# A change to a kernel

A Trainium2 kernel in Tile for eight cores. Each change is traced through the code before it is run; then its result is given, and at the end why.

## The inputs

From the reference program:

~~~python
D_MODEL = 1024
BATCH = 1
SEQ = 1024
DEPTH = 1
CHUNK = 64
Q_BLOCK = 128
HEAD_DIM = 64
DA_HEADS = 4
DA_VDIM = 2 * HEAD_DIM
DA_QK_WIDTH = DA_HEADS * 2 * HEAD_DIM
DA_WIDTH = DA_HEADS * DA_VDIM
SB_HEADS = 8
SB_WIDTH = SB_HEADS * HEAD_DIM
MIX_WIDTH = DA_WIDTH + SB_WIDTH
IN_WIDTH = 2 * DA_QK_WIDTH + DA_WIDTH + 3 * SB_WIDTH
ROPE_THETA = 500000.0
ROPE_DIM = HEAD_DIM // 4
PEER_HEADS = 8
PEER_QDIM = 256
PEER_HALF = PEER_QDIM // 2
N_KEYS = 128
N_EXPERTS = N_KEYS * N_KEYS
PEER_TOPK = 16
PEER_TOKEN_BLOCK = 128
EPS = 1e-6
kernel_name = "hybrid_diffattn_stickbreaking_peer"
_drawn_inputs = setup_float32
def setup_float32(seed: int = 0) -> dict:
    key = jax.random.key(0)
    ks = jax.random.split(key, 12)
    f32 = jnp.float32
    nrm = lambda k, shp, sc: jax.random.normal(k, shp, f32) * sc
    return {
        "x": nrm(ks[0], (BATCH, SEQ, D_MODEL), 1.0),
        "norm1_g": 1.0 + nrm(ks[1], (DEPTH, D_MODEL), 0.02),
        "w_in": nrm(ks[2], (DEPTH, D_MODEL, IN_WIDTH), D_MODEL ** -0.5),
        "da_qk_norm_g": 1.0 + nrm(ks[3], (DEPTH, 2, HEAD_DIM), 0.02),
        "da_lambda": nrm(ks[4], (DEPTH, 4, HEAD_DIM), 0.1),
        "da_subln_g": 1.0 + nrm(ks[5], (DEPTH, DA_VDIM), 0.02),
        "w_out": nrm(ks[6], (DEPTH, MIX_WIDTH, D_MODEL), MIX_WIDTH ** -0.5),
        "norm2_g": 1.0 + nrm(ks[7], (DEPTH, D_MODEL), 0.02),
        "peer_wq": nrm(ks[8], (DEPTH, D_MODEL, PEER_HEADS * PEER_QDIM), D_MODEL ** -0.5),
        "peer_keys": nrm(ks[9], (DEPTH, PEER_HEADS, 2, N_KEYS, PEER_HALF), PEER_HALF ** -0.5),
        "peer_u": nrm(ks[10], (DEPTH, N_EXPERTS, D_MODEL), D_MODEL ** -0.5),
        "peer_v": nrm(ks[11], (DEPTH, N_EXPERTS, D_MODEL), PEER_HEADS ** -0.5),
    }
def setup_float32(seed=0):
    import zlib
    import numpy as np
    out = dict(_drawn_inputs(seed))
    spreads = {}
    factors = {'da_lambda': 126.824, 'da_subln_g': 2.898, 'norm2_g': 4.259}
    for name, (base, spread) in spreads.items():
        noise = np.random.default_rng([zlib.crc32(name.encode()), seed]).standard_normal(out[name].shape)
        drawn = base * np.exp(spread * noise) if base else spread * noise
        out[name] = __import__('jax').numpy.asarray(drawn.astype(out[name].dtype))
    for name, factor in factors.items():
        out[name] = (out[name] * factor).astype(out[name].dtype)
    return out
def setup_inputs():
    return {k: jnp.asarray(v).astype(jnp.bfloat16) for k, v in setup_float32(0).items()}
~~~

## The kernel

This version passes the check below.

~~~python
import math
from contextlib import ExitStack
import ml_dtypes
import numpy as np
from concourse import bass, mybir
from concourse.kernels.custom_comms.mesh import (
    tile_mesh_allgather_device,
    tile_mesh_alltoall_device,
    tile_mesh_reducescatter_device,
)
BF = mybir.dt.bfloat16
F32 = mybir.dt.float32
U32 = mybir.dt.uint32
I32 = mybir.dt.int32
AF = mybir.ActivationFunctionType
OP = mybir.AluOpType
AX = mybir.AxisListType
GROUPS = [list(range(8))]
EPS = 1e-6
NEG = -1e30
def input_shard_spec():
    ax = ("core_a", "core_b", "hbm")
    return {
        "peer_u": (None, ax, None),
        "peer_v": (None, ax, None),
    }
def _consts():
    p = np.arange(128)
    parts = {}
    parts["ident"] = np.eye(128)
    blk = p // 64
    parts["bones"] = (blk[:, None] == blk[None, :]) / 64.0
    rot = np.zeros((128, 128))
    for base in (0, 64):
        for d in range(8):
            rot[base + d + 8, base + d] = -1.0
            rot[base + d, base + d + 8] = 1.0
    parts["rot"] = rot
    parts["msb"] = np.where(p[:, None] >= p[None, :], NEG, 0.0)
    parts["mdq"] = np.where(blk[None, :] > blk[:, None], NEG, 0.0)
    parts["mdk"] = np.where(blk[:, None] > blk[None, :], NEG, 0.0)
    parts["negtri"] = -(p[:, None] >= p[None, :]).astype(np.float32)
    parts["negones"] = -np.ones((128, 128))
    sl, cur = {}, 0
    for k, v in parts.items():
        sl[k] = (cur, cur + v.shape[1])
        cur += v.shape[1]
    data = np.concatenate([v.astype(np.float32) for v in parts.values()], axis=1).astype(ml_dtypes.bfloat16)
    pos = np.arange(1024, dtype=np.float32)
    inv = (1.0 / (500000.0 ** (np.arange(0, 16, 2, dtype=np.float32) / 16))).astype(np.float32)
    ang = pos[None, :] * inv[:, None]
    cs = np.zeros((16, 2, 1024), np.float32)
    for half in (0, 8):
        cs[half : half + 8, 0] = np.cos(ang)
        cs[half : half + 8, 1] = np.sin(ang)
    off = [0, 16, 32, 40] + [48 + 4 * i for i in range(12)]
    rows = np.repeat(p, 16)
    return data, sl, cs, rows.astype(np.float32).astype(ml_dtypes.bfloat16), off
def kernel(tc, ins, outs):
    nc = tc.nc
    out = outs[0]
    x = ins["x"][0]
    w_in = ins["w_in"][0]
    pu = ins["peer_u"][0]
    pv = ins["peer_v"][0]
    cdata, csl, csdata, rowdata, offs = _consts()
    cdram = nc.inline_tensor(cdata, name="kconsts")
    csdram = nc.inline_tensor(csdata, name="krope")
    rowdram = nc.inline_tensor(rowdata, name="krows")
    hdram = nc.dram_tensor("hres_scratch", [128, 1024], F32)
    ncc = cdata.shape[1]
    sy, sc, ve, te, gp = nc.sync, nc.scalar, nc.vector, nc.tensor, nc.gpsimd
    pid = nc.sync.partition_id()
    with ExitStack() as st:
        pers = st.enter_context(tc.sbuf_pool(name="pers", bufs=1))
        cst = pers.tile([128, ncc], BF, name="cst")
        def C(name, lo=0, hi=None):
            a, b = csl[name]
            return cst[:, a + lo : (b if hi is None else a + hi)]
        uT = pers.tile([128, 8, 2048], BF, name="uT")
        wq = pers.tile([128, 8, 2048], BF, name="wq", tag="wqv")
        keysT = pers.tile([128, 1, 2048], BF, name="keysT")
        xn2T = pers.tile([128, 8, 128], BF, name="xn2T")
        hres = pers.tile([128, 1024], F32, name="hres")
        small = pers.tile([128, 64], F32, name="small")
        irep = pers.tile([128, 128, 16], BF, name="irep")
        epsb = pers.tile([128, 1], F32, name="epsb")
        ve.memset(epsb[:], EPS)
        sc.preload_act_table_set("natural_log_exp_and_others")
        with tc.sbuf_pool(name="att", bufs=1) as att, tc.sbuf_pool(name="att2", bufs=2) as att2, tc.psum_pool(name="psa", bufs=2) as psp:
            def ps2(dt=F32, n=1024):
                return psp.tile([128, n], dt, name="ps", tag="ps")
            def ps1(dt=F32, n=512):
                return psp.tile([128, n], dt, name="po", tag="po", bufs=4)
            def pst():
                return psp.tile([128, 512], BF, name="pt", tag="ps")
            g1 = att.tile([128, 8], BF, name="g1")
            gqk = att.tile([128, 1], BF, name="gqk")
            wS = att.tile([128, 8, 448], BF, name="wS")
            xT = att.tile([128, 8, 1024], BF, name="xT", tag="xa")
            lpt = att.tile([128, 256], BF, name="lpt")
            subg = att.tile([128, 128], BF, name="subg")
            g2row = att.tile([128, 1024], BF, name="g2row")
            onesd = att.tile([128, 128], BF, name="onesd")
            wrm = att.tile([128, 512], BF, name="wrm")
            csT = att.tile([128, 2, 1024], F32, name="csT", tag="t_cs")
            xown = att.tile([128, 1024], BF, name="xown")
            wo = att.tile([128, 8, 1024], BF, name="wo")
            a2r = att.tile([128, 8, 192], BF, name="a2r")
            ve.memset(onesd[:], 1.0 / 1024)
            ve.memset(wrm[:], 0.0)
            gp.memset(csT[:, 0, :], 1.0)
            gp.memset(csT[:, 1, :], 0.0)
            cols = [
                (128, 64, 1536 + pid * 64),
                (192, 64, 2048 + pid * 64),
                (0, 64, pid * 64),
                (64, 64, 512 + pid * 64),
                (256, 64, 2560 + pid * 64),
                (320, 128, 1024 + (pid // 2) * 128),
            ]
            with nc.allow_non_contiguous_dma(reason="tiny vectors"):
                sc.dma_start(out=g1[:], in_=ins["norm1_g"][0].rearrange("(c p) -> p c", p=128))
                sc.dma_start(out=gqk[:], in_=ins["da_qk_norm_g"][0].rearrange("a d -> (a d)").unsqueeze(1))
            def load_w(o, n, s):
                sy.dma_start(
                    out=wS[:, :, o : o + n],
                    in_=w_in[:, bass.ds(s, n)].rearrange("(c p) n -> p c n", p=128),
                )
            for o, n, s in cols[:4]:
                load_w(o, n, s)
            for t in range(0, 1024, 512):
                sy.dma_start_transpose(out=xT[:, :, t : t + 512], in_=x[t : t + 512, :])
            sy.dma_start(out=cst[:], in_=cdram[:, :])
            for o, n, s in cols[4:]:
                load_w(o, n, s)
            for o in (0, 64):
                sy.dma_start(out=csT[o : o + 16], in_=csdram[:, :, :])
            sy.dma_start(out=lpt[:], in_=ins["da_lambda"][0].rearrange("a d -> (a d)").partition_broadcast(128))
            sy.dma_start(out=subg[:], in_=ins["da_subln_g"][0].partition_broadcast(128))
            sy.dma_start(out=g2row[:], in_=ins["norm2_g"][0].partition_broadcast(128))
            sy.dma_start_transpose(out=keysT[:], in_=ins["peer_keys"][0].rearrange("h c n d -> (h c n) d"))
            for eb in range(4):
                sy.dma_start_transpose(out=uT[:, :, eb * 512 : eb * 512 + 512], in_=pu[eb * 512 : eb * 512 + 512, :])
            sy.dma_start(out=wo[:], in_=ins["w_out"][0].rearrange("(c p) n -> p c n", p=128))
            sy.dma_start(out=xown[:], in_=x[bass.ds(pid * 128, 128), :])
            wqv = ins["peer_wq"][0].rearrange("(c p) n -> p c n", p=128)
            for grp in range(2):
                sy.dma_start(out=wq[:, :, grp * 1024 : grp * 1024 + 1024], in_=wqv[:, :, grp * 1024 : grp * 1024 + 1024])
            sy.dma_start(out=irep[:].rearrange("p a b -> p (a b)"), in_=rowdram[:].partition_broadcast(128))
            def warm(n):
                pw = ps1()
                for k in range(n):
                    ins_ = te.matmul(pw[:], lhsT=wrm[:, 0:128], rhs=wrm[:], start=True, stop=True)
                    tc.keep_in_program_order(ins_)
            warm(30)
            def fold(eng, lo, hi):
                for c in range(8):
                    eng.tensor_scalar(out=wS[:, c, lo:hi], in0=wS[:, c, lo:hi], scalar1=g1[:, c : c + 1], scalar2=None, op0=OP.mult)
            def chunks(lo):
                r = []
                while lo < 1024:
                    hi = min(1024, (lo // 512 + 1) * 512)
                    r.append((lo, hi))
                    lo = hi
                return r
            def mm(o, l, r, start, stop):
                te.matmul(o, lhsT=l, rhs=r, start=start, stop=stop, skip_group_check=True)
            rbc = att.tile([128, 1024], F32, name="rbc", tag="t_rbc")
            rT = att.tile([128, 8], F32, name="rT")
            qkb = att.tile([128, 2, 1024], BF, name="qkb", tag="t_x")
            qa = att.tile([128, 1024], BF, name="qa")
            ka = att.tile([128, 1024], BF, name="ka")
            gqf = att.tile([128, 1], F32, name="gqf")
            rotg = att.tile([128, 128], BF, name="rotg")
            vAB = att.tile([128, 8, 196], BF, name="vAB")
            a2s = att.tile([128, 8, 192], BF, name="a2s")
            racc = att.tile([128, 1024], BF, name="racc", tag="t_racc")
            nmb = att.tile([128, 8], BF, name="nmb")
            rz = att.tile([128, 8], F32, name="rz")
            toff = [sum(1024 - 128 * bb for bb in range(b)) for b in range(8)]
            tri_n = toff[7] + 128
            def tv(t, b, lo, hi):
                return t[:, toff[b] + lo - b * 128 : toff[b] + hi - b * 128]
            spT = att.tile([128, tri_n], BF, name="spT")
            aT = att.tile([128, tri_n], BF, name="aT")
            qb, kb = qkb[:, 0, :], qkb[:, 1, :]
            gp.memset(qkb[0:64], 0.0)
            gp.memset(qa[64:128, :], 0.0)
            gp.memset(ka[64:128, :], 0.0)
            gp.memset(ka[64:65, :], 1.0)
            gp.memset(vAB[:, :, 192:193], 1.0)
            half = [slice(0, 512), slice(512, 1024)]
            def squares(hf):
                sq = []
                for c2 in range(4):
                    q = att2.tile([128, 2, 512], BF, name=f"sq{c2 % 2}")
                    xs = xT[:, 2 * c2 : 2 * c2 + 2, half[hf]]
                    if c2 % 2 == 0:
                        ve.tensor_mul(out=q[:], in0=xs, in1=xs)
                    else:
                        sc.activation(q[:], xs, AF.Square)
                    sq.append(q)
                return sq
            def stats(hf, sq):
                pss = ps1()
                for k in range(2):
                    ve.tensor_add(out=sq[2 * k][:], in0=sq[2 * k][:], in1=sq[2 * k + 1][:])
                    for c in range(2):
                        te.matmul(pss[:], lhsT=onesd[:], rhs=sq[2 * k][:, c, :], start=k == 0 and c == 0, stop=k == 1 and c == 1)
                return pss
            def stats_out(hf, pss):
                lnr = att2.tile([128, 512], F32, name="lnr")
                sc.activation(lnr[:], pss[:], AF.Ln, bias=epsb[:])
                sc.activation(rbc[:, half[hf]], lnr[:], AF.Exp, scale=-0.5)
            def project(hf, o, pa):
                for c in range(8):
                    te.matmul(pa[:, o * 512 : o * 512 + 512], lhsT=wS[:, c, o * 128 : o * 128 + 128], rhs=xT[:, c, half[hf]], start=c == 0, stop=c == 7)
            def scale_rows(hf, pa):
                ts = half[hf]
                qkr = att2.tile([128, 512], F32, name="qkr")
                ve.tensor_mul(out=qkr[:], in0=pa[:, 0:512], in1=rbc[:, ts])
                qnb = att2.tile([128, 512], BF, name="qnb", tag="sqn")
                sc.copy(qnb[:], qkr[:])
                sqq = att2.tile([128, 512], BF, name="sqq", tag="sqn")
                sc.activation(sqq[:], qkr[:], AF.Square)
                t1 = att2.tile([128, 512], F32, name="t1")
                sc.activation(t1[:], qkr[:], AF.Copy, scale=gqf[:])
                gp.tensor_mul(out=t1[:], in0=t1[:], in1=csT[:, 0, ts])
                return qnb, sqq, t1
            def sb_rows(hf, pa):
                ts = half[hf]
                ve.scalar_tensor_tensor(out=qkb[64:128, 0, ts], in0=pa[0:64, 512:1024], scalar=0.125, in1=rbc[0:64, ts], op0=OP.mult, op1=OP.mult)
                ve.tensor_mul(out=qkb[64:128, 1, ts], in0=pa[64:128, 512:1024], in1=rbc[64:128, ts])
            def head_mm(qnb, sqq):
                pr, pq = ps1(), ps1()
                te.matmul(pr[:], lhsT=rotg[:], rhs=qnb[:], start=True, stop=True)
                te.matmul(pq[:], lhsT=C("bones"), rhs=sqq[:], start=True, stop=True)
                return pr, pq
            def head_rn(pq):
                rn = att2.tile([128, 512], F32, name="rn", tag="lnr")
                sc.activation(rn[:], pq[:], AF.Ln, bias=epsb[:])
                sc.activation(rn[:], rn[:], AF.Exp, scale=-0.5)
                return rn
            def rope(hf, pr, t1):
                t2 = att2.tile([128, 512], F32, name="t2", bufs=1)
                ve.tensor_mul(out=t2[:], in0=pr[:], in1=csT[:, 1, half[hf]])
                ve.tensor_add(out=t1[:], in0=t1[:], in1=t2[:])
            def qk_out(hf, t1, rn):
                ve.tensor_mul(out=qa[0:64, half[hf]], in0=t1[0:64], in1=rn[0:64])
                ve.tensor_mul(out=ka[0:64, half[hf]], in0=t1[64:128], in1=rn[64:128])
            def token_rms(hf):
                dg = att2.tile([128, 4, 128], F32, name="dg", tag="qkr")
                gp.tensor_mul(out=dg[:], in0=rbc[:, half[hf]].rearrange("p (b f) -> p b f", b=4), in1=C("ident").unsqueeze(1).to_broadcast([128, 4, 128]))
                ve.reduce_sum(out=rT[:, hf * 4 : hf * 4 + 4], in_=dg[:], axis=AX.X)
            units = [(6, 7), (4, 5), (3,), (2,), (1,), (0,)]
            def span(u):
                if u == (6, 7):
                    return ps1(), {6: -768, 7: -640}, 0
                if u == (4, 5):
                    return ps2(), {4: -512, 5: -128}, 0
                return ps2(), {u[0]: 0}, u[0] * 128
            def unit_out(t, u, p, p0):
                n = sum(1024 - b * 128 for b in u)
                return t[:, toff[u[0]] : toff[u[0]] + n], p[:, p0 : p0 + n]
            def softplus(u):
                pz, z0, p0 = span(u)
                for b in u:
                    for lo, hi in chunks(b * 128):
                        dg = lo == b * 128
                        o = z0[b]
                        mm(pz[:, lo + o : hi + o], kb[:, b * 128 : b * 128 + 128], qb[:, lo:hi], True, not dg)
                        if dg:
                            mm(pz[:, lo + o : lo + o + 128], C("ident"), C("msb"), False, True)
                dst, src = unit_out(spT, u, pz, p0)
                tc.keep_in_program_order(sc.activation(dst, src, AF.Softplus))
            def rowmax(i):
                pS = ps2() if i >= 4 else ps1()
                kend = i * 128 + 128
                for lo, hi in ((0, min(512, kend)), (512, kend)):
                    if hi <= lo:
                        continue
                    dg = lo <= i * 128 < hi
                    mm(pS[:, lo:hi], qa[:, i * 128 : i * 128 + 128], ka[:, lo:hi], True, not dg)
                    if dg:
                        mm(pS[:, i * 128 : kend], C("ident"), C("mdq"), False, True)
                ve.tensor_reduce(out=nmb[:, i : i + 1], in_=pS[:, 0:kend], axis=AX.X, op=OP.max, negate=True)
            def maxrow(hf):
                pm = ps1()
                for i in range(4):
                    mm(pm[64:65, i * 128 : i * 128 + 128], nmb[:, hf * 4 + i : hf * 4 + i + 1], C("ident"), True, True)
                ve.tensor_copy(qa[64:65, half[hf]], pm[64:65, :])
            def values(b):
                pv_ = ps1()
                for c in range(8):
                    te.matmul(pv_[:, 0:192], lhsT=xT[:, c, b * 128 : b * 128 + 128], rhs=wS[:, c, 256:448], start=c == 0, stop=c == 7)
                sc.activation(vAB[:, b, 0:192], pv_[:, 0:192], AF.Copy, scale=rT[:, b : b + 1])
            def sb_weights(u):
                pz, z0, p0 = span(u)
                for b in reversed(u):
                    if b < 7:
                        lo = (b + 1) * 128
                        if b == 6:
                            ve.tensor_copy(racc[:, lo:], tv(spT, 7, lo, 1024))
                        else:
                            ve.tensor_copy(racc[:, lo : lo + 128], tv(spT, b + 1, lo, lo + 128))
                            ve.tensor_add(out=racc[:, lo + 128 :], in0=racc[:, lo + 128 :], in1=tv(spT, b + 1, lo + 128, 1024))
                    o = z0[b]
                    for lo, hi in chunks(b * 128):
                        dg = lo == b * 128
                        mm(pz[:, lo + o : hi + o], kb[:, b * 128 : b * 128 + 128], qb[:, lo:hi], True, False)
                        if dg:
                            mm(pz[:, lo + o : lo + o + 128], C("ident"), C("msb"), False, False)
                        rl = max(lo, (b + 1) * 128)
                        mm(pz[:, lo + o : hi + o], C("negtri"), tv(spT, b, lo, hi), False, rl >= hi)
                        if rl < hi:
                            mm(pz[:, rl + o : hi + o], C("negones"), racc[:, rl:hi], False, True)
                dst, src = unit_out(aT, u, pz, p0)
                sc.activation(dst, src, AF.Exp)
            def da_exp(u):
                pS, z0, p0 = span(u)
                for b in u:
                    o = z0[b]
                    for lo, hi in chunks(b * 128):
                        dg = lo == b * 128
                        mm(pS[:, lo + o : hi + o], ka[:, b * 128 : b * 128 + 128], qa[:, lo:hi], True, not dg)
                        if dg:
                            mm(pS[:, lo + o : lo + o + 128], C("ident"), C("mdk"), False, True)
                dst, src = unit_out(pT, u, pS, p0)
                sc.activation(dst, src, AF.Exp, scale=0.125)
            MS = mybir.EngineType
            with tc.manual_schedule(engines={MS.Activation, MS.DVE, MS.Pool, MS.PE}):
                fold(ve, 0, 256)
                ve.tensor_copy(gqf[:], gqk[:])
                pa0 = ps2()
                project(0, 0, pa0)
                pss = stats(0, squares(0))
                stats_out(0, pss)
                project(0, 1, pa0)
                pa1 = ps2()
                project(1, 0, pa1)
                sq = squares(1)
                ve.tensor_scalar(out=rotg[:], in0=C("rot"), scalar1=gqf[:], scalar2=None, op0=OP.mult)
                qnb, sqq, t10 = scale_rows(0, pa0)
                pr0, pq0 = head_mm(qnb, sqq)
                pss = stats(1, sq)
                stats_out(1, pss)
                project(1, 1, pa1)
                rn0 = head_rn(pq0)
                sb_rows(0, pa0)
                rope(0, pr0, t10)
                fold(ve, 256, 448)
                qnb, sqq, t11 = scale_rows(1, pa1)
                sb_rows(1, pa1)
                pr1, pq1 = head_mm(qnb, sqq)
                rn1 = head_rn(pq1)
            with tc.manual_schedule(engines={MS.Activation, MS.DVE, MS.Pool}):
                qk_out(0, t10, rn0)
                rope(1, pr1, t11)
                qk_out(1, t11, rn1)
                for u in units:
                    softplus(u)
                sc.preload_act_table_set("natural_log_exp_and_others")
                for i in range(4):
                    rowmax(i)
                maxrow(0)
                token_rms(0)
                token_rms(1)
                sb_weights(units[0])
                values(0)
                rowmax(4)
                values(1)
                sb_weights(units[1])
                rowmax(5)
                values(2)
                values(3)
                rowmax(6)
                sb_weights(units[2])
                values(4)
                rowmax(7)
                maxrow(1)
                for k in range(3):
                    sb_weights(units[3 + k])
                    values(5 + k)
                lpr = att.tile([128, 128], F32, name="lpr")
                lv = lpt[:].rearrange("p (a b d) -> p a b d", a=2, b=2)
                ve.tensor_mul(out=lpr[:].rearrange("p (a d) -> p a d", a=2), in0=lv[:, :, 0, :], in1=lv[:, :, 1, :])
                ls = small[:, 0:2]
                ve.reduce_sum(out=ls, in_=lpr[:].rearrange("p (a d) -> p a d", a=2), axis=AX.X)
                le = small[:, 2:4]
                sc.activation(le, ls, AF.Exp)
                neglam = small[:, 4:5]
                ve.tensor_tensor(out=neglam, in0=le[:, 1:2], in1=le[:, 0:1], op=OP.subtract)
                ve.tensor_scalar(out=neglam, in0=neglam, scalar1=-0.2, scalar2=None, op0=OP.add)
                ve.tensor_scalar(out=subg[:], in0=subg[:], scalar1=0.8, scalar2=None, op0=OP.mult)
                pT = att.tile([128, tri_n], BF, name="pT", tag="xa")
                for u in reversed(units):
                    da_exp(u)
                po = psp.tile([128, 8, 64], F32, name="pv", tag="po", bufs=4)
                for i in range(8):
                    for b in range(i + 1):
                        mm(po[:, i, :], tv(aT, b, i * 128, i * 128 + 128), vAB[:, b, 0:64], b == 0, b == i)
                ve.tensor_copy(a2s[:, :, 0:64], po[:])
                for i0, i1 in ((0, 3), (3, 6), (6, 8)):
                    po = ps1()
                    pv3 = po[:, 0:387].rearrange("p (i f) -> p i f", i=3)[:, 0 : i1 - i0, :]
                    for i in range(i0, i1):
                        for b in range(i + 1):
                            mm(pv3[:, i - i0, :], tv(pT, b, i * 128, i * 128 + 128), vAB[:, b, 64:193], b == 0, b == i)
                    ve.reciprocal(rz[:, i0:i1], pv3[:, :, 128])
                    ve.tensor_tensor(out=a2s[:, i0:i1, 64:192], in0=pv3[:, :, 0:128], in1=rz[:, i0:i1].unsqueeze(2).to_broadcast([128, i1 - i0, 128]), op=OP.mult)
            tile_mesh_alltoall_device(tc, a2r[:], a2s[:], replica_groups=GROUPS)
            warm(8)
            mixT = att.tile([128, 8, 128], BF, name="mixT")
            pt = pst()
            mixb = att.tile([128, 512], BF, name="mixb")
            sc.copy(mixb[:].rearrange("p (h f) -> p h f", h=8), a2r[:, :, 0:64])
            for c in range(4):
                te.transpose(pt[:, c * 128 : c * 128 + 128], mixb[:, c * 128 : c * 128 + 128], C("ident"))
            sc.copy(mixT[:, 4:8, :].rearrange("p c t -> p (c t)"), pt[:])
            ph = [ps1(), ps1()]
            for d in range(2):
                for c in range(4, 8):
                    mm(ph[d][:], mixT[:, c, :], wo[:, c, d * 512 : d * 512 + 512], c == 4, False)
            oa = att.tile([128, 4, 128], F32, name="oa", tag="t_oa")
            rv = a2r[:].rearrange("p (h c) f -> p h c f", c=2)
            ve.scalar_tensor_tensor(out=oa[:], in0=rv[:, :, 1, 64:192], scalar=neglam, in1=rv[:, :, 0, 64:192], op0=OP.mult, op1=OP.add)
            oasq = att.tile([128, 4, 128], F32, name="oasq", tag="t_racc")
            ms = small[:, 8:12]
            for h in range(2):
                sc.activation(oasq[:, h, :], oa[:, h, :], AF.Square, accum_out=ms[:, h : h + 1])
            ve.tensor_mul(out=oasq[:, 2:4], in0=oa[:, 2:4], in1=oa[:, 2:4])
            ve.reduce_sum(out=ms[:, 2:4], in_=oasq[:, 2:4], axis=AX.X)
            sc.activation(ms, ms, AF.Ln, scale=1.0 / 128, bias=epsb[:])
            sc.activation(ms, ms, AF.Exp, scale=-0.5)
            mix = att.tile([128, 512], BF, name="mix")
            ve.tensor_tensor(out=oa[:], in0=oa[:], in1=subg[:].unsqueeze(1).to_broadcast([128, 4, 128]), op=OP.mult)
            pt = pst()
            for h in range(4):
                hs = slice(h * 128, h * 128 + 128)
                if h % 2 == 0:
                    ve.tensor_scalar(out=mix[:, hs], in0=oa[:, h, :], scalar1=ms[:, h : h + 1], scalar2=None, op0=OP.mult)
                else:
                    sc.activation(mix[:, hs], oa[:, h, :], AF.Copy, scale=ms[:, h : h + 1])
                te.transpose(pt[:, hs], mix[:, hs], C("ident"))
            ve.tensor_copy(mixT[:, 0:4, :].rearrange("p c t -> p (c t)"), pt[:])
            hsq = att.tile([128, 1024], BF, name="hsq", tag="t_rbc")
            hg = att.tile([128, 1024], F32, name="hg", tag="t_cs")
            ss = small[:, 12:15]
            for d in range(2):
                sl = slice(d * 512, d * 512 + 512)
                for c in range(4):
                    mm(ph[d][:], mixT[:, c, :], wo[:, c, sl], False, c == 3)
                ve.tensor_add(out=hres[:, sl], in0=ph[d][:], in1=xown[:, sl])
                sc.activation(hsq[:, sl], hres[:, sl], AF.Square, accum_out=ss[:, d : d + 1])
                (gp if d == 0 else ve).tensor_mul(out=hg[:, sl], in0=hres[:, sl], in1=g2row[:, sl])
            ve.tensor_add(out=ss[:, 2:3], in0=ss[:, 0:1], in1=ss[:, 1:2])
            rs = ss[:, 2:3]
            sc.activation(rs, rs, AF.Ln, scale=1.0 / 1024, bias=epsb[:])
            sc.activation(rs, rs, AF.Exp, scale=-0.5)
            warm(10)
            xn = att.tile([128, 1024], BF, name="xn", tag="t_x")
            for d in range(2):
                sl = slice(d * 512, d * 512 + 512)
                pt = pst()
                if d == 0:
                    ve.tensor_scalar(out=xn[:, sl], in0=hg[:, sl], scalar1=rs, scalar2=None, op0=OP.mult)
                else:
                    sc.activation(xn[:, sl], hg[:, sl], AF.Copy, scale=rs)
                for c in range(4 * d, 4 * d + 4):
                    te.transpose(pt[:, (c % 4) * 128 : (c % 4) * 128 + 128], xn[:, c * 128 : c * 128 + 128], C("ident"))
                dst = xn2T[:, 4 * d : 4 * d + 4, :].rearrange("p c t -> p (c t)")
                if d == 0:
                    ve.tensor_copy(dst, pt[:])
                else:
                    sc.copy(dst, pt[:])
        pb = st.enter_context(tc.sbuf_pool(name="peer", bufs=1))
        psp = st.enter_context(tc.psum_pool(name="psb", bufs=2))
        def psq(dt=F32, n=512):
            return psp.tile([128, n], dt, name="ps", tag="ps", bufs=4)
        def psu():
            return psp.tile([128, 1024], F32, name="pu", tag="pu")
        xnall = pb.tile([128, 8, 8, 128], BF, name="xnall")
        hid = pb.tile([128, 16, 1024], BF, name="hid")
        idxT = pb.tile([128, 3, 128], BF, name="idxT")
        hq = pb.tile([128, 8, 128], F32, name="hq")
        tile_mesh_allgather_device(tc, xnall[:].rearrange("p r c t -> p r (c t)"), xn2T[:].rearrange("p c t -> p (c t)"), "R P F -> S P R F", replica_groups=GROUPS)
        sy.dma_start(out=hdram[:, :], in_=hres[:])
        with tc.sbuf_pool(name="rt", bufs=1) as rt:
            cdec = rt.tile([128, 4096], BF, name="cdec")
            for a in range(16):
                gp.memset(cdec[:, a * 128 : a * 128 + 128], float(offs[a]))
                gp.memset(cdec[:, 2048 + a * 128 : 2176 + a * 128], float(a))
            qT = rt.tile([128, 2, 16, 128], BF, name="qT")
            scs = rt.tile([128, 16, 128], F32, name="scs")
            def scores(grp):
                pk = psq()
                for j in range(4):
                    bl = grp * 4 + j
                    for lv_ in range(2):
                        mm(pk[:, j * 128 : j * 128 + 128], qT[:, lv_, bl, :], keysT[:, 0, bl * 128 : bl * 128 + 128], lv_ == 0, lv_ == 1)
                sc.copy(scs[:, grp * 4 : grp * 4 + 4, :].rearrange("p a t -> p (a t)"), pk[:])
            for grp in range(4):
                pq = psq()
                for j in range(4):
                    for c in range(8):
                        bl = grp * 4 + j
                        mm(pq[:, j * 128 : j * 128 + 128], wq[:, c, bl * 128 : bl * 128 + 128], xn2T[:, c, :], c == 0, c == 7)
                qh = qT[:, 0, grp * 4 : grp * 4 + 4, :].rearrange("p a t -> p (a t)")
                sc.copy(qh, pq[:])
                ve.tensor_tensor(out=qT[:, 1, grp * 4 : grp * 4 + 4, :].rearrange("p a t -> p (a t)"), in0=pq[:], in1=qh, op=OP.subtract)
                if grp:
                    scores(grp - 1)
            scores(3)
            vS = pers.tile([128, 16, 1024], BF, name="vS", tag="wqv")
            sy.dma_start(out=vS[:], in_=pv.rearrange("(b p) d -> p b d", p=128))
            vals = rt.tile([128, 16, 16], F32, name="vals")
            idx = rt.tile([128, 16, 16], U32, name="idx")
            for bl in range(16):
                s = scs[:, bl, :]
                ve.max(out=vals[:, bl, 0:8], in_=s)
                ve.max_index(out=idx[:, bl, 0:8], in_max=vals[:, bl, 0:8], in_values=s)
                ve.match_replace(out=s, in_to_replace=vals[:, bl, 0:8], in_values=s, imm_value=-3e38)
                ve.max(out=vals[:, bl, 8:16], in_=s)
                ve.max_index(out=idx[:, bl, 8:16], in_max=vals[:, bl, 8:16], in_values=s)
            vv = vals[:].rearrange("p (h c) k -> p h c k", c=2)
            v1, v2 = vv[:, :, 0, :], vv[:, :, 1, :]
            cand = rt.tile([128, 8, 96], F32, name="cand")
            for a in range(4):
                nb = 16 if a < 2 else 8
                o = a * 16 if a < 2 else 32 + (a - 2) * 8
                ve.tensor_tensor(out=cand[:, :, o : o + nb], in0=v2[:, :, 0:nb], in1=v1[:, :, a : a + 1].to_broadcast([128, 8, nb]), op=OP.add)
            for b in range(4):
                ve.tensor_tensor(
                    out=cand[:, :, 48:96].rearrange("p h (a b) -> p h a b", b=4)[:, :, :, b],
                    in0=v1[:, :, 4:16],
                    in1=v2[:, :, b : b + 1].to_broadcast([128, 8, 12]),
                    op=OP.add,
                )
            idf = rt.tile([128, 16, 16], BF, name="idf")
            gp.tensor_copy(idf[:], idx[:])
            iv = idf[:].rearrange("p (h c) k -> p h c k", c=2)
            di = rt.tile([128, 8, 16], BF, name="di")
            gp.tensor_copy(di[:, :, 0:1], iv[:, :, 0, 0:1])
            gp.tensor_tensor(out=di[:, :, 1:16], in0=iv[:, :, 0, 1:16], in1=iv[:, :, 0, 0:15], op=OP.subtract)
            rep = rt.tile([128, 2, 16, 128], BF, name="rep")
            for h in range(8):
                gp.tensor_copy(rep[:, 0, :, h * 16 : h * 16 + 16], di[:, h, :].unsqueeze(2).to_broadcast([128, 16, 16]))
                gp.tensor_copy(rep[:, 1, :, h * 16 : h * 16 + 16], iv[:, h, 1, :].unsqueeze(2).to_broadcast([128, 16, 16]))
            best = rt.tile([128, 8, 16], F32, name="best")
            ci = rt.tile([128, 8, 16], U32, name="ci")
            for h in range(8):
                s = cand[:, h, :]
                ve.max(out=best[:, h, 0:8], in_=s)
                ve.max_index(out=ci[:, h, 0:8], in_max=best[:, h, 0:8], in_values=s)
                ve.match_replace(out=s, in_to_replace=best[:, h, 0:8], in_values=s, imm_value=-3e38)
                ve.max(out=best[:, h, 8:16], in_=s)
                ve.max_index(out=ci[:, h, 8:16], in_max=best[:, h, 8:16], in_values=s)
            gx = rt.tile([128, 8, 16], F32, name="gx")
            ve.tensor_tensor(out=gx[:], in0=best[:], in1=best[:, :, 0:1].to_broadcast([128, 8, 16]), op=OP.subtract)
            sc.activation(gx[:].rearrange("p h k -> p (h k)"), gx[:].rearrange("p h k -> p (h k)"), AF.Exp)
            lst = rt.tile([128, 3, 128], BF, name="lst")
            cb = rt.tile([128, 128], BF, name="cb")
            cif = ci[:].rearrange("p h k -> p (h k)")
            ve.tensor_copy(cb[:], cif)
            w1 = rt.tile([128, 128], F32, name="w1")
            w2 = rt.tile([128, 128], F32, name="w2")
            ve.tensor_scalar(out=w1[:], in0=cb[:], scalar1=48.0, scalar2=4.0, op0=OP.is_lt, op1=OP.mult)
            ve.tensor_scalar(out=w2[:], in0=cb[:], scalar1=32.0, scalar2=8.0, op0=OP.is_lt, op1=OP.mult)
            wi = rt.tile([128, 128], U32, name="wi")
            ve.scalar_tensor_tensor(out=wi[:], in0=w1[:], scalar=3.0, in1=w2[:], op0=OP.add, op1=OP.add)
            ve.tensor_tensor(out=wi[:], in0=wi[:], in1=cif, op=OP.bitwise_and)
            bb = rt.tile([128, 128], BF, name="bb")
            ve.tensor_copy(bb[:], wi[:])
            for side in range(2):
                src = cb if side == 0 else bb
                mk = rt.tile([128, 16, 128], BF, name="mk", tag="mk")
                ve.tensor_tensor(
                    out=mk[:],
                    in0=src[:].unsqueeze(1).to_broadcast([128, 16, 128]),
                    in1=cdec[:, side * 2048 : side * 2048 + 2048].rearrange("p (a k) -> p a k", a=16),
                    op=OP.is_ge if side == 0 else OP.is_equal,
                )
                ve.tensor_mul(out=mk[:], in0=mk[:], in1=rep[:, side])
                m2 = rt.tile([128, 8, 128], BF, name="m2", tag="m2")
                ve.tensor_add(out=m2[:], in0=mk[:, 0::2, :], in1=mk[:, 1::2, :])
                m3 = rt.tile([128, 4, 128], BF, name="m3", tag="m3")
                ve.tensor_add(out=m3[:], in0=m2[:, 0::2, :], in1=m2[:, 1::2, :])
                m4 = rt.tile([128, 2, 128], BF, name="m4", tag="m4")
                ve.tensor_add(out=m4[:], in0=m3[:, 0::2, :], in1=m3[:, 1::2, :])
                ve.tensor_add(out=lst[:, side, :], in0=m4[:, 0, :], in1=m4[:, 1, :])
            gs = small[:, 16:24]
            ve.reduce_sum(out=gs, in_=gx[:], axis=AX.X)
            ve.reciprocal(gs, gs)
            ve.tensor_tensor(out=lst[:, 2, :].rearrange("p (h k) -> p h k", h=8), in0=gx[:], in1=gs.unsqueeze(2).to_broadcast([128, 8, 16]), op=OP.mult)
            pl = psq(BF)
            for a in range(3):
                te.transpose(pl[:, a * 128 : a * 128 + 128], lst[:, a, :], C("ident"))
            ve.tensor_copy(idxT[:].rearrange("p a t -> p (a t)"), pl[:, 0:384])
        gt = st.enter_context(tc.sbuf_pool(name="gt", bufs=2))
        def gates(q):
            gsend = gt.tile([128, 128, 32], BF, name="gsend")
            grecv = gt.tile([128, 8, 512], BF, name="grecv", bufs=4)
            for g in range(2):
                t0 = q * 32 + g * 16
                def col(a):
                    return idxT[:, a, t0 : t0 + 16].unsqueeze(1).to_broadcast([128, 128, 16])
                o1 = gt.tile([128, 128, 16], BF, name="o1")
                o2 = gt.tile([128, 128, 16], BF, name="o2")
                ve.tensor_tensor(out=o2[:], in0=irep[:], in1=col(1), op=OP.is_equal)
                ve.tensor_tensor(out=o1[:], in0=irep[:], in1=col(0), op=OP.is_equal)
                ve.tensor_mul(out=o1[:], in0=o1[:], in1=col(2))
                for t4 in range(4):
                    pg = psq()
                    for tt in range(4):
                        mm(pg[:, tt * 128 : tt * 128 + 128], o2[:, :, t4 * 4 + tt], o1[:, :, t4 * 4 + tt], True, True)
                    sc.copy(gsend[:, :, g * 16 + t4 * 4 : g * 16 + t4 * 4 + 4], pg[:].rearrange("p (t i) -> p i t", t=4))
            tile_mesh_alltoall_device(tc, grecv[:], gsend[:].rearrange("p (s i) t -> p s (i t)", s=8), replica_groups=GROUPS, stream="gates")
            return grecv
        def apply(q, grecv):
            for i4 in range(4):
                sl = slice(i4 * 4, i4 * 4 + 4)
                for g in range(2):
                    gv = grecv[:].rearrange("p r (i g t) -> p g i r t", i=16, g=2)[:, g]
                    lo = (2 * q + g) * 128
                    hv = hid[:, :, lo : lo + 128].rearrange("p i (r t) -> p i r t", r=8)
                    ve.tensor_mul(out=hv[:, sl], in0=hv[:, sl], in1=gv[:, sl])
        grecvs = [gates(q) for q in range(4)]
        for eb in range(16):
            pu_ = psu()
            for th in range(2):
                for c in range(8):
                    te.matmul(pu_[:, th * 512 : th * 512 + 512], lhsT=uT[:, c, eb * 128 : eb * 128 + 128], rhs=xnall[:, th * 4 : th * 4 + 4, c, :], start=c == 0, stop=c == 7)
            sc.activation(hid[:, eb, :].rearrange("p (q r t) -> p r q t", q=8, r=8), pu_[:].rearrange("p (r q t) -> p r q t", r=8, q=8), AF.Gelu)
            if eb == 0:
                tc.keep_in_program_order(sc.dma_start(out=hq[:], in_=hdram[:, :].rearrange("(q t) (a f) -> (t a) q f", q=8, a=8)))
        for q in range(4):
            apply(q, grecvs[q])
        io = pers.tile([128, 16384], BF, name="io", tag="uT")
        parts = io[:, 0:8192]
        evs = io[:, 8192:16384]
        ov = out[0].rearrange("(r q t) (a f) -> q (t a) r f", r=8, q=8, a=8)
        with tc.manual_schedule(engines={mybir.EngineType.Pool}):
            for g0, ng in [(g, 1) for g in range(8)]:
                part = parts[:, g0 * 1024 : (g0 + ng) * 1024].rearrange("p (a g f) -> p a g f", a=8, g=ng)
                for g in range(ng):
                    po = [psq(), psq()]
                    order = [(eb, d) for eb in range(16) for d in range(2)]
                    if g0 + g == 7:
                        order = [(eb, d) for d in range(2) for eb in range(16)]
                    for eb, d in order:
                        l = hid[:, eb, (g0 + g) * 128 : (g0 + g) * 128 + 128]
                        mm(po[d][:], l, vS[:, eb, d * 512 : d * 512 + 512], eb == 0, eb == 15)
                    for d in range(2):
                        pv2 = po[d][:].rearrange("p (a f) -> p a f", a=4)
                        dst = part[:, 4 * d : 4 * d + 4, g, :]
                        if d == 0:
                            ve.tensor_copy(dst, pv2)
                        else:
                            sc.copy(dst, pv2)
                n = ng * 128
                red = gt.tile([128, 256], BF, name="red")
                tile_mesh_reducescatter_device(tc, red[:, 0:n], part.rearrange("p a g f -> p (a g f)"), "R (S t) (a e) -> S (t a) e", sizes={"t": 16, "a": 8}, replica_groups=GROUPS)
                fo = gt.tile([128, 256], BF, name="fo")
                gp.tensor_add(out=fo[:, 0:n], in0=red[:, 0:n], in1=hq[:, g0 : g0 + ng, :].rearrange("p g f -> p (g f)"))
                ev = evs[:, g0 * 1024 : (g0 + ng) * 1024].rearrange("p (r e) -> p r e", r=8)
                tile_mesh_allgather_device(tc, ev, fo[:, 0:n], "R P F -> S P R F", replica_groups=GROUPS, stream="out")
                for g in range(ng):
                    sy.dma_start(out=ov[g0 + g], in_=ev[:, :, g * 128 : g * 128 + 128])
~~~

## The check

Each version is built for the chip and then run in the instruction-level simulator with its race detector on. The run must end, and the outputs must be finite and agree with the reference within bounds. A version can fail by a data race, a semaphore race, a deadlock, NaN or inf, wrong values, a read of memory that it has not written, or a refusal by the build. The simulator fills memory that was never written with NaN and refuses most reads of bytes that still belong to an earlier tile. Tile gives a tile its slot at its first write; tiles of one tag take their slots in the order in which the code first writes them, while other ready work may be reordered; a deadlock over slots is found when the kernel is built.

## Change 1, to the kernel above

~~~diff
--- before.py
+++ after.py
@@ -97,7 +97,7 @@
             g1 = att.tile([128, 8], BF, name="g1")
             gqk = att.tile([128, 1], BF, name="gqk")
             wS = att.tile([128, 8, 448], BF, name="wS")
-            xT = att.tile([128, 8, 1024], BF, name="xT", tag="xa")
+            xT = pers.tile([128, 8, 1024], BF, name="xT", tag="xa")
             lpt = att.tile([128, 256], BF, name="lpt")
             subg = att.tile([128, 128], BF, name="subg")
             g2row = att.tile([128, 1024], BF, name="g2row")
@@ -147,7 +147,6 @@
             wqv = ins["peer_wq"][0].rearrange("(c p) n -> p c n", p=128)
             for grp in range(2):
                 sy.dma_start(out=wq[:, :, grp * 1024 : grp * 1024 + 1024], in_=wqv[:, :, grp * 1024 : grp * 1024 + 1024])
-            sy.dma_start(out=irep[:].rearrange("p a b -> p (a b)"), in_=rowdram[:].partition_broadcast(128))
             def warm(n):
                 pw = ps1()
                 for k in range(n):
@@ -329,6 +328,8 @@
                 dst, src = unit_out(pT, u, pS, p0)
                 sc.activation(dst, src, AF.Exp, scale=0.125)
             MS = mybir.EngineType
+            cx = ExitStack()
+            cc = cx.enter_context(tc.collective(replica_groups=GROUPS, shared_outs=[a2r[:]], sems=1))
             with tc.manual_schedule(engines={MS.Activation, MS.DVE, MS.Pool, MS.PE}):
                 fold(ve, 0, 256)
                 ve.tensor_copy(gqf[:], gqk[:])
@@ -393,7 +394,7 @@
                 ve.tensor_tensor(out=neglam, in0=le[:, 1:2], in1=le[:, 0:1], op=OP.subtract)
                 ve.tensor_scalar(out=neglam, in0=neglam, scalar1=-0.2, scalar2=None, op0=OP.add)
                 ve.tensor_scalar(out=subg[:], in0=subg[:], scalar1=0.8, scalar2=None, op0=OP.mult)
-                pT = att.tile([128, tri_n], BF, name="pT", tag="xa")
+                pT = pers.tile([128, tri_n], BF, name="pT", tag="xa")
                 for u in reversed(units):
                     da_exp(u)
                 po = psp.tile([128, 8, 64], F32, name="pv", tag="po", bufs=4)
@@ -409,8 +410,14 @@
                             mm(pv3[:, i - i0, :], tv(pT, b, i * 128, i * 128 + 128), vAB[:, b, 64:193], b == 0, b == i)
                     ve.reciprocal(rz[:, i0:i1], pv3[:, :, 128])
                     ve.tensor_tensor(out=a2s[:, i0:i1, 64:192], in0=pv3[:, :, 0:128], in1=rz[:, i0:i1].unsqueeze(2).to_broadcast([128, i1 - i0, 128]), op=OP.mult)
-            tile_mesh_alltoall_device(tc, a2r[:], a2s[:], replica_groups=GROUPS)
-            warm(8)
+            inc = cc.remote_dma_broadcast_einops(a2r[:], a2s[:], remote_sem=cc.sems[0], rearrange="R P S F -> S P R F")
+            cc.wait_inc(cc.sems[0], inc, acquire=[a2r[:]])
+            cx.close()
+            warm(9)
+            xnall = pers.tile([128, 8, 8, 128], BF, name="xnall", tag="xa")
+            xnf = xnall[:].rearrange("p r c t -> p r (c t)")
+            cx = ExitStack()
+            cc = cx.enter_context(tc.collective(replica_groups=GROUPS, shared_outs=[xnf], sems=1, stream="ag"))
             mixT = att.tile([128, 8, 128], BF, name="mixT")
             pt = pst()
             mixb = att.tile([128, 512], BF, name="mixb")
@@ -444,6 +451,7 @@
                     sc.activation(mix[:, hs], oa[:, h, :], AF.Copy, scale=ms[:, h : h + 1])
                 te.transpose(pt[:, hs], mix[:, hs], C("ident"))
             ve.tensor_copy(mixT[:, 0:4, :].rearrange("p c t -> p (c t)"), pt[:])
+            warm(2)
             hsq = att.tile([128, 1024], BF, name="hsq", tag="t_rbc")
             hg = att.tile([128, 1024], F32, name="hg", tag="t_cs")
             ss = small[:, 12:15]
@@ -480,11 +488,12 @@
             return psp.tile([128, n], dt, name="ps", tag="ps", bufs=4)
         def psu():
             return psp.tile([128, 1024], F32, name="pu", tag="pu")
-        xnall = pb.tile([128, 8, 8, 128], BF, name="xnall")
         hid = pb.tile([128, 16, 1024], BF, name="hid")
         idxT = pb.tile([128, 3, 128], BF, name="idxT")
         hq = pb.tile([128, 8, 128], F32, name="hq")
-        tile_mesh_allgather_device(tc, xnall[:].rearrange("p r c t -> p r (c t)"), xn2T[:].rearrange("p c t -> p (c t)"), "R P F -> S P R F", replica_groups=GROUPS)
+        inc = cc.remote_dma_broadcast_einops(xnf, xn2T[:].rearrange("p c t -> p (c t)"), remote_sem=cc.sems[0], repeat="R P F -> S P R F")
+        cc.wait_inc(cc.sems[0], inc, acquire=[xnf])
+        cx.close()
         sy.dma_start(out=hdram[:, :], in_=hres[:])
         with tc.sbuf_pool(name="rt", bufs=1) as rt:
             cdec = rt.tile([128, 4096], BF, name="cdec")
@@ -511,6 +520,8 @@
                 ve.tensor_tensor(out=qT[:, 1, grp * 4 : grp * 4 + 4, :].rearrange("p a t -> p (a t)"), in0=pq[:], in1=qh, op=OP.subtract)
                 if grp:
                     scores(grp - 1)
+                if grp == 2:
+                    tc.keep_in_program_order(sc.dma_start(out=irep[:].rearrange("p a b -> p (a b)"), in_=rowdram[:].partition_broadcast(128)))
             scores(3)
             vS = pers.tile([128, 16, 1024], BF, name="vS", tag="wqv")
             sy.dma_start(out=vS[:], in_=pv.rearrange("(b p) d -> p b d", p=128))
~~~

### Trace

1. Hunks in order.
 - `xT` moves from `att` to `pers`, under tag `xa`.
 - The `irep` load leaves the sync queue.
 - A collective `cc` opens before the first manual schedule, with `shared_outs=[a2r[:]]`, one semaphore and the default stream.
 - `pT` moves to `pers`, tag `xa`.
 - The all-to-all helper becomes an explicit broadcast, wait and close. `warm(8)` becomes `warm(9)`. `xnall` moves to `pers`, tag `xa`, and a second collective opens on stream "ag".
 - `warm(2)` is added (PSUM tag `po`).
 - `xnall` leaves `pb`, and the all-gather helper becomes broadcast, wait and close.
 - The `irep` load returns on the scalar queue at `grp == 2`.

2. Tag `xa`, sizes per partition. `xT` is 8 x 1024 x 2 = 16384 bytes. `pT` has tri_n = 1024+896+...+128 = 4608 elements, so 9216 bytes. `xnall` is 8 x 8 x 128 x 2 = 16384 bytes. The slot is 16384 bytes. In the attention phase `pers` gains 16384 and `att` loses 16384. In the peer phase `pers` gains 16384 and `pb` loses 16384. Both peaks are unchanged.

3. Can `pers` take a new tag after `att`, `att2` and the PSUM pool are open? `att` is opened before `att2` in the same `with`, and `g1 = att.tile(...)` and all its later tags come after `att2` is open. An outer pool therefore grows under an inner one already, and the space is settled in scheduling.

4. Slot order in `xa`, bufs=1. First writes come as `xT` (sync transposes), `pT` (`da_exp`), then `xnall`. The last readers of `xT` are the matmuls of `values(7)`, which is `values(5 + k)` with k=2, before `da_exp` in the code. `pT` waits for them as it did in `att`. The last readers of `pT` are the PV matmuls for i=6,7 with `tv(pT, b, ...)`. They precede the second collective. No `xT` reader stands after `pT`, and no `pT` reader after `xnall`, so the tag has no cycle.

5. Could a peer write `xnall` here while this core still reads `pT`? A peer's send reads `xn2T`, which derives from `rs`, `hres`, `mixT` and so from that peer's `a2r`. That `a2r` is complete only when this core's block of `a2s` has arrived. The blocks are written by `ve.tensor_tensor(out=a2s[:, i0:i1, 64:192], in0=pv3...`, after the PV matmuls that read `pT`. Every peer's data therefore depends on this core having finished with `pT`, even apart from the ready signal that declares `xnf`.

6. Could a peer write `a2r` too early, now that the collective opens before the projections? `a2r` is an `att` tile with its own tag, and no line writes or reads it before the broadcast. The first readers are `sc.copy(mixb..., a2r[:, :, 0:64])` and the `rv` view in `oa`. Both stand after `cc.wait_inc(cc.sems[0], inc, acquire=[a2r[:]])`, which names the whole tile.

7. Shapes. `a2r` and `a2s` are both [128, 8, 192]; "R P S F -> S P R F" has source P S F, destination P R F, with S=R=8. For the gather, the source is [128, 1024] and `xnf` is [128, 8, 1024]; "R P F -> S P R F" fits and is the string the removed helper took. The increment passed to `wait_inc` is the returned `inc`, not a constant. Each collective asks for `sems=1` and uses `sems[0]` once. How the methods count inside is not printed.

8. Semaphore sharing: the first `cx.close()` comes before the second `tc.collective`, and the second carries its own stream "ag". It closes before `gates` opens "gates" traffic. The later reduce-scatter on the default stream comes after the first collective has been waited for and closed. No two open collectives share a printed semaphore.

9. Ready signals beside DMA transposes. The first collective now opens near the transposes into `xT`, `keysT` and `uT`. The Trainium skill's hang page warns that remote writes, even semaphore-only ones, can hang a core whose crossbar transposes are in flight. All `dma_start_transpose` lines precede the opening in code, and Tile serializes transposes against remote-DMA sends. Whether a bare ready signal counts among those sends is not printed. The transposes write fresh tiles and wait for nothing later, so any such wait ends.

10. Can an early wait block an engine under manual schedule? Opening sends this core's readiness; waiting for peers belongs to the send, which stands after both `manual_schedule` blocks. Pool's ordered work (`t1`, `dg`) thus does not follow the exchange. All eight cores run the same sequence, so there is no crossed order between collectives.

11. The second collective opens inside `att` and closes after `att` has ended and `pb` and `psb` have been entered. Its shared output is in `pers`, and its source `xn2T` is also in `pers`, so closing `att` frees nothing that it uses. The non-nested exit could matter if the context took a stack of its own; the printed lines show no such allocation. This remains the main unknown.

12. PSUM. Tag `po` has four one-bank slots. After the exchange the first writes are `warm(9)`, `ph[0]`, `ph[1]`, `warm(2)`, `warm(10)`. While `ph` is open two slots are held and the warm tiles take the others. Each warm tile is released after its matmuls, and none waits for the end of `ph`. The groups in `ph[d]`, begun with `c == 4` as start and continued with start False, sit in their own banks, so the `start=True` of `warm(2)` does not clear their bits. `wrm` is memset at the top, and `hsq`, which shares no tag with it, leaves it intact.

13. `irep`. The only writer is now the scalar DMA after the third group's `sc.copy`; the readers are `in0=irep[:]` in `gates`, called after the `rt` block. The view is 128 x 16 = 2048 elements and `rowdata` is `np.repeat(p, 16)`, 2048 as well. It is a plain BF to BF copy, legal on the scalar queue. `irep` has its own tag, so no other tile's bytes are involved. None of the earlier scalar copies needs `irep`.

14. Names: the first read of `xnall` is `rhs=xnall[:, th * 4 : th * 4 + 4, c, :]`, after `acquire=[xnf]` covers all 8 x 1024 columns. `xnf`, `cc` and `cx` remain in function scope past the `with`. `xn2T` is written in both halves before the broadcast and not again.

15. Weighing. No printed line yields a certain fault. The riskiest new access is remote data landing in `xnall` over `pT`; it is closed by the chain through `a2s` in step 5 and by `shared_outs=[xnf]`. Residual risk lies in the collective held across the pool's exit and in the early ready signal, either of which would most likely appear as a build refusal or a hang. The forecast is a pass.

Verdict before the run: it passes the check (chance of passing: 80 in 100).

### Result

The version passed the check.

## Why change 1 passed

A near version read memory that it had not written, or went out of bounds:

~~~text
concourse.bass_interp.WorkerFailure: Worker process crashed during simulation: 1 (exit code 1), 2 (exit code 1), 3 (exit code 1), 4 (exit code 1), 5 (exit code 1), 6 (exit code 1), 7 (exit code 1), 8 (exit code 1)
Worker 1 raised RuntimeError: Attempt to read data for sbuf tensor irep_106 (id: 13) accessed memory that's uninitialized
(The other workers' errors are in this exception's `raised`, and on stderr.)
~~~

From that version to this one:

~~~diff
--- before.py
+++ after.py
@@ -521,4 +521,6 @@
                 if grp:
                     scores(grp - 1)
+                if grp == 2:
+                    tc.keep_in_program_order(sc.dma_start(out=irep[:].rearrange("p a b -> p (a b)"), in_=rowdram[:].partition_broadcast(128)))
             scores(3)
             vS = pers.tile([128, 16, 1024], BF, name="vS", tag="wqv")
@@ -643,5 +645,4 @@
             sc.activation(hid[:, eb, :].rearrange("p (q r t) -> p r q t", q=8, r=8), pu_[:].rearrange("p (r q t) -> p r q t", r=8, q=8), AF.Gelu)
             if eb == 0:
-                tc.keep_in_program_order(sc.dma_start(out=irep[:].rearrange("p a b -> p (a b)"), in_=rowdram[:].partition_broadcast(128)))
                 tc.keep_in_program_order(sc.dma_start(out=hq[:], in_=hdram[:, :].rearrange("(q t) (a f) -> (t a) q f", q=8, a=8)))
         for q in range(4):
~~~

The place that could most easily have broken is `irep`. Change 1 removes its only writer, the `sy.dma_start` among the early loads, so some new line must fill it before `gates` reads it with `in0=irep[:]`. In this version that line is the scalar DMA under `if grp == 2:`, inside the query loop of the `rt` block. It stands before the `gates(q)` calls in the code, so Tile records write then read and makes the vector compare wait for the DMA.

The near version issued the same DMA under `if eb == 0:` in the expert loop, after `grecvs = [gates(q) for q in range(4)]`. Tile takes dependencies from the order in which the code traces accesses, so the compares had no earlier writer, and the simulator stopped on `irep_106` with "accessed memory that's uninitialized". The two versions differ only in that line's position.

The remote pushes also hold. `acquire=[a2r[:]]` and `acquire=[xnf]` make this core's later reads wait for the announced counts. A peer's push into `xnall` cannot land on `pT` in use, since the peer's `xn2T` depends on this core's `a2s`, whose last part is written after the matmuls that read `pT`.

The trace in hindsight. The forecast was right. Step 13 decided it: the `irep` writer precedes `gates`, which is where the near version failed. The sums recount: 16384 bytes for `xT` and `xnall`, 4608 elements and 9216 bytes for `pT`, 2048 elements for `irep`. Steps 7, 9, 10 and 11 leaned on builder internals that are not printed: the counts behind `inc`, whether a ready signal counts as a send, where the wait for peers sits, and the collective held past the pool's exit. The pass settles these for build and simulator only; the ready signal beside transposes on a chip is not run.

To carry over. When a load is moved later to another queue, check that its new line still stands in the code before the first call that reads the buffer, because Tile orders a read only after writes already traced.
